# A change to a kernel

A Trainium2 kernel in Tile. Each change is traced through the code before it is run; then its result is given, and at the end why.

## The inputs

From the reference program:

~~~python
D_MODEL = 1024
BATCH = 1
SEQ = 256
DEPTH = 2
CHUNK = 64
Q_BLOCK = 128
NORM_EPS = 1e-6
POOL_WIDTH = D_MODEL // 4
POOL_GROUPS = 4
POOL_GROUP_DIM = POOL_WIDTH // POOL_GROUPS
POOL_WINDOWS = (2, 4, 8, 16)
CONV_WIDTH = D_MODEL // 4
CONV_K = 3
SGU_WIDTH = D_MODEL // 4
SGU_GROUPS = 4
SGU_GROUP_DIM = SGU_WIDTH // SGU_GROUPS
SGU_SEG = 128
DIFF_HEADS = 4
DIFF_QK_DIM = 64
DIFF_V_DIM = 2 * DIFF_QK_DIM
ATTN_WIDTH = DIFF_HEADS * DIFF_V_DIM
REL_BUCKETS = 32
REL_MAX_DIST = 128
N_SOFTMAX_MAPS = 2 * DIFF_HEADS
N_BRANCH = 4
D_FF = 2816
N_EXPERTS = 8
TOP_K = 2
D_FF_EXPERT = 3584
N_DENSE = (DEPTH + 1) // 2
N_MOE = DEPTH // 2
OFF_POOL = 0
OFF_CONV = OFF_POOL + POOL_WIDTH
OFF_SGU = OFF_CONV + 3 * CONV_WIDTH
OFF_ATTN = OFF_SGU + 2 * SGU_WIDTH
OFF_GATE = OFF_ATTN + 3 * ATTN_WIDTH
IN_COLS = OFF_GATE + N_BRANCH * D_MODEL
kernel_name = "hybrid_pool_conv_sgu_diffattn_moe"
~~~

The reference program's inputs, by name, type and shape:

~~~text
x: float32 [1, 256, 1024]
rel_bias: float32 [32, 8]
norm1_g: float32 [2, 1024]
w_in: float32 [2, 1024, 7168]
pool_w: float32 [2, 4, 64, 64]
pool_scale: float32 [2, 256]
conv_w: float32 [2, 3, 256]
sgu_ln_g: float32 [2, 256]
sgu_w: float32 [2, 4, 128, 128]
sgu_b: float32 [2, 4, 128]
q_norm_g: float32 [2, 64]
k_norm_g: float32 [2, 64]
diff_lambda: float32 [2, 4, 64]
subln_g: float32 [2, 128]
w_branch_pool: float32 [2, 256, 1024]
w_branch_conv: float32 [2, 256, 1024]
w_branch_sgu: float32 [2, 256, 1024]
w_branch_attn: float32 [2, 512, 1024]
w_out: float32 [2, 1024, 1024]
norm2_g: float32 [2, 1024]
ffn_w_gate_up: float32 [1, 1024, 5632]
ffn_w_down: float32 [1, 2816, 1024]
router_w: float32 [1, 1024, 8]
moe_w_gate_up: float32 [1, 8, 1024, 7168]
moe_w_down: float32 [1, 8, 3584, 1024]
~~~

## The kernel

This version passes the check below. Parts that the changes do not touch are left out, as marked.

~~~python
import math
from contextlib import ExitStack
import numpy as np
import concourse.bass as bass
import concourse.tile as tile
from concourse import mybir
from concourse._compat import with_exitstack
F32 = mybir.dt.float32
F32R = mybir.dt.float32r
I32 = mybir.dt.int32
U32 = mybir.dt.uint32
AF = mybir.ActivationFunctionType
OP = mybir.AluOpType
AX = mybir.AxisListType
S = 256
D = 1024
# ... lines 17 to 22 left out
NE = 8
EPS = 1e-6
NEG = -1e30
# ... lines 26 to 29 left out
def trunk(ctx: ExitStack, tc: tile.TileContext, x, rel_bias, norm1_g, w_in, pool_w, pool_scale,
# ... lines 31 to 35 left out
    mm = nc.tensor.matmul
    V = nc.vector
    A = nc.scalar
    const = ctx.enter_context(tc.tile_pool(name="const", bufs=1))
    rawp = ctx.enter_context(tc.tile_pool(name="raw", bufs=RAW_BUFS))
    hlp = ctx.enter_context(tc.tile_pool(name="hl", bufs=HL_BUFS))
    psm = ctx.enter_context(tc.tile_pool(name="psm", bufs=4, space=bass.MemoryType.PSUM))
    dram = ctx.enter_context(tc.tile_pool(name="scratch", bufs=1, space=bass.MemoryType.DRAM))
# ... lines 44 to 51 left out
    for l in range(2):
        def gates(b):
            return [cols(w_in[l], OFF_GATE + b * D + 256 * i) for i in range(4)]
        def projection(w):
            return [rows(w[l], 256 * i) for i in range(w.shape[1] // 256)]
# ... lines 57 to 85 left out
    raw = {}
    def prep(u):
# ... lines 88 to 91 left out
            raw[i] = rawp.tile([128, a, c], F32, tag="raw", name="raw")
# ... lines 93 to 101 left out
        A.copy(h, t)
        V.tensor_sub(lo, t, h.bitcast(F32))
        ready[u] = (h, lo)
    def nxt():
# ... lines 106 to 110 left out
        return ready.pop(u)
    def mm3(o, lh, ll, rh, rl, start, stop):
        mm(o, lh, rh, start=start, stop=False, skip_group_check=True)
        mm(o, lh, rl, start=False, stop=False, skip_group_check=True)
        mm(o, ll, rh, start=False, stop=stop, skip_group_check=True)
    loaded = {"set": None}
    TANH_SETS = ("exp_and_others", "gelu_and_others", "silu_and_others")
    def act_set(*names):
        if loaded["set"] not in names:
            A.preload_act_table_set(names[0])
# ... lines 121 to 123 left out
    def bank(tag="mm"):
        return (psm if tag == "mm" else psa["p"]).tile([128, 512], F32, tag=tag, name=tag)
    vrow = const.tile([128, 128], F32, name="vrow")
    nc.gpsimd.memset(vrow, 0.0)
    A.dma_start(vrow[0:16], norm1_g.rearrange("l (k p) -> (l k) p", p=128))
    A.dma_start(vrow[16:32], norm2_g.rearrange("l (k p) -> (l k) p", p=128))
    A.dma_start(vrow[32:36], pool_scale.rearrange("l (k p) -> (l k) p", p=128))
    A.dma_start(vrow[36:48], conv_w.rearrange("l j (k p) -> (l j k) p", p=128))
    A.dma_start(vrow[48:50], subln_g)
    for h in range(2):
        A.dma_start(vrow[50:52, h * 64:h * 64 + 64], q_norm_g)
        A.dma_start(vrow[52:54, h * 64:h * 64 + 64], k_norm_g)
    jp = const.tile([128, 128], F32, name="jp")
    nc.gpsimd.iota(jp, pattern=[[1, 128]], base=0, channel_multiplier=-1,
                   allow_small_or_imprecise_dtypes=True)
    ident = const.tile([128, 128], F32, name="ident")
    V.tensor_scalar(ident, jp, 0.0, None, op0=OP.is_equal)
    ones = const.tile([128, 128], F32, name="ones")
    V.memset(ones, 1.0)
    epsc = const.tile([128, 1], F32, name="epsc")
    V.memset(epsc, EPS)
    hT = const.tile([128, KT, S], F32, name="hT")
    cv = const.tile([128, 128], F32, name="cv")
    g2c = cv[:, 24:32]
    dense = ExitStack()
    dw = dense.enter_context(tc.tile_pool(name="dense", bufs=1))
    psa["p"] = dense.enter_context(tc.tile_pool(name="psa", bufs=4, space=bass.MemoryType.PSUM))
    xt = dw.tile([128, 2, D], F32, tag="merged", name="xt")
    x2 = x[0].rearrange("(i p) d -> p i d", p=128)
    for i in range(2):
        nc.sync.dma_start(xt[:, i], x2[:, i])
    for i in range(2):
        for half in range(2):
            ps = bank()
            for j in range(4):
                nc.tensor.transpose(ps[:, j * 128:j * 128 + 128],
                                    xt[:, i, (half * 4 + j) * 128:(half * 4 + j + 1) * 128], ident)
            V.tensor_copy(hT[:, half * 4:half * 4 + 4, i * 128:i * 128 + 128],
                          ps.rearrange("p (k t) -> p k t", k=4))
# ... lines 163 to 178 stand in the diff
        return ps.rearrange("p (n t) -> p n t", n=2)
    def newton(r, r0, v, t):
# ... lines 181 to 196 stand in the diff
    def norm_in(b, g):
        for k in (2 * b, 2 * b + 1):
            A.activation(xh[:, k], hT[:, k], AF.Copy, scale=g[:, k:k + 1])
            V.scalar_tensor_tensor(xl[:, k], hT[:, k], g[:, k:k + 1], xh[:, k].bitcast(F32),
                                   op0=OP.mult, op1=OP.subtract)
    def norm_sq():
        for b in range(4):
            sqs[b] = work(b)
            A.activation(sqs[b], hT[:, 2 * b:2 * b + 2], AF.Square)
# ... lines 206 to 221 stand in the diff
            for kk in range(4):
                k = half * 4 + kk
                for n in range(2):
                    c = slice(n * 128, n * 128 + 128)
                    mm3(ps[:, n * S:n * S + S], h[:, kk, c], lo[:, kk, c], xh[:, k], xl[:, k],
                        k == 0 and n == 0, k == KT - 1)
    def tm_block(ps):
        for half in range(2):
            h, lo = nxt()
            for kk in range(4):
# ... lines 232 to 236 left out
    def row_block(accs, yh, yl, k0, first, last, hook=None):
        def part(b, k, w):
            for n in range(2):
                c = slice((2 * b + n) * 128, (2 * b + n + 1) * 128)
                mm3(accs[b][:, n * S:n * S + S], w[0][:, 0, c], w[1][:, 0, c], yh[:, k0 + k], yl[:, k0 + k],
                    first and n == 0 and k == 0, last and k == 1)
        w = [nxt(), nxt()]
        for b in range(4):
            for k in range(2):
                part(b, k, w[k])
            if hook:
                hook(b)
    for b in range(4):
        norm_in(b, cv[:, 0:8])
    norm_sq()
    bias = dw.tile([128, 8, 256], F32, name="bias")
    def make_bias():
        oneh = dw.tile([32, 384], F32, tag="at", name="oneh")
# ... lines 255 to 262 stand in the diff
        ps = bank()
        mm(ps[0:8, :384], rbt, oneh, start=True, stop=True)
        vb = dw.tile([8, 384], F32, tag="e", name="vb")
        V.tensor_copy(vb, ps[0:8, :384])
        sc = dram.tile([8, 384], F32, name="relb")
        nc.gpsimd.dma_start(sc, vb)
        tmp = dw.tile([128, 8, 256], F32, tag="merged", name="brev")
        for m in range(8):
# ... lines 271 to 282 stand in the diff
        g1 = cv[:, l * 8:l * 8 + 8]
        psc = cv[:, 32 + 2 * l:34 + 2 * l]
        cw = cv[:, 36 + 6 * l:42 + 6 * l]
        small = {}
        def loads():
            pw = dw.tile([128, 2, 128], F32, name="pw")
            nc.gpsimd.memset(pw, 0.0)
            for t in range(2):
                for s in range(2):
                    nc.gpsimd.dma_start(pw[s * 64:s * 64 + 64, t, s * 64:s * 64 + 64], pool_w[l, 2 * t + s])
            sw = dw.tile([128, 4, 128], F32, name="sw")
            nc.gpsimd.dma_start(sw, sgu_w[l].rearrange("g p q -> p g q"))
            lg = dw.tile([128, 256], F32, name="lg")
            nc.gpsimd.dma_start(lg, bass.AP(tensor=sgu_ln_g.tensor, offset=sgu_ln_g.offset + l * 256,
                                            ap=[[0, 128], [1, 256]]))
            sb = dw.tile([128, 2, 128], F32, name="sb")
            for t in range(2):
                for s in range(2):
                    nc.gpsimd.dma_start(sb[s * 64:s * 64 + 64, t],
                                        bass.AP(tensor=sgu_b.tensor,
                                                offset=sgu_b.offset + (l * 4 + 2 * t + s) * 128,
                                                ap=[[0, 64], [1, 128]]))
            dl = dw.tile([128, 4, 64], F32, name="dl")
            nc.gpsimd.dma_start(dl, bass.AP(tensor=diff_lambda.tensor, offset=diff_lambda.offset + l * 256,
                                            ap=[[0, 128], [64, 4], [1, 64]]))
            small.update(pw=pw, sw=sw, lg=lg, sb=sb, dl=dl)
        def prepare():
            dl = small["dl"]
            pr = dw.tile([128, 2, 64], F32, name="dlp")
            sm = dw.tile([128, 2], F32, name="dls")
            lam = dw.tile([128, 1], F32, name="lam")
            V.tensor_mul(pr, dl[:, 0:4:2], dl[:, 1:4:2])
            V.tensor_reduce(sm, pr, axis=AX.X, op=OP.add)
            act_set(LN_EXP, "exp_and_others")
            A.activation(sm, sm, AF.Exp)
            V.scalar_tensor_tensor(lam, sm[:, 0:1], lam_init, sm[:, 1:2], op0=OP.add, op1=OP.subtract)
            qg = dw.tile([128, 1], F32, name="qg")
            V.tensor_scalar(qg, cv[:, 50 + l:51 + l], 0.125, None, op0=OP.mult)
            sg = dw.tile([128, 1], F32, name="sg")
            V.tensor_scalar(sg, cv[:, 48 + l:49 + l], 1.0 - lam_init, None, op0=OP.mult)
            small.update(lam=lam, qg=qg, sg=sg)
        def sgu_weights():
            ps = bank()
            for g in range(4):
                nc.tensor.transpose(ps[:, g * 128:g * 128 + 128], small["sw"][:, g], ident)
            wt = dw.tile([128, 4, 128], F32, name="wt")
            V.tensor_copy(wt, ps.rearrange("p (g q) -> p g q", g=4))
            nc.gpsimd.affine_select(wt, wt, pattern=[[0, 4], [1, 128]], compare_op=OP.is_ge, fill=0.0,
                                    base=0, channel_multiplier=-1)
            small["wt"] = wt
        q = dw.tile([128, 8, S], F32, name="q")
        va = dw.tile([128, 2, 512], F32, name="va")
# ... lines 335 to 361 stand in the diff
        att = {}
        halves = ((0, 256), (256, 384))
        def att_s(h, m):
            def f():
                if m == 0:
                    att[h] = (dw.tile([128, 2, 384], F32, tag="e", name="e"),
                              dw.tile([128, 2, 2], F32, tag="mx", name="mx", bufs=2),
                              dw.tile([128, 2, 2], F32, tag="sm", name="sm", bufs=2))
                e, mx, sm = att[h]
                ps = bank()
                r = slice(m * 64, m * 64 + 64)
                mm(ps[:, 0:256], q[r, h, 128:256], q[r, 4 + h, :], start=True, stop=True)
                mm(ps[:, 256:384], q[r, h, 0:128], q[r, 4 + h, 0:128], start=True, stop=True)
                V.tensor_add(e[:, m, 0:256], ps[:, 0:256], bias[:, 2 * h + m])
                V.tensor_add(e[:, m, 256:384], ps[:, 256:384], bias[:, 2 * h + m, 128:256])
                act_set("exp_and_others")
                for i, (a, z) in enumerate(halves):
                    V.tensor_reduce(mx[:, m, i:i + 1], e[:, m, a:z], axis=AX.X, op=OP.max, negate=True)
                    A.activation(e[:, m, a:z], e[:, m, a:z], AF.Exp, bias=mx[:, m, i:i + 1],
                                 accum_out=sm[:, m, i:i + 1])
            return f
        def att_d(h):
            def f():
                e, mx, sm = att[h]
                V.reciprocal(sm, sm)
                V.tensor_scalar(sm[:, 1], sm[:, 1], small["lam"], None, op0=OP.mult)
                for i, (a, z) in enumerate(halves):
                    V.tensor_scalar(e[:, 1, a:z], e[:, 1, a:z], sm[:, 1, i:i + 1], None, op0=OP.mult)
                for i, (a, z) in enumerate(halves):
                    V.scalar_tensor_tensor(e[:, 0, a:z], e[:, 0, a:z], sm[:, 0, i:i + 1], e[:, 1, a:z],
                                           op0=OP.mult, op1=OP.subtract)
                att[h] = e
            return f
        def att_t(h):
            def f():
                e = att[h]
                ps = bank()
                for j, c in enumerate((256, 0, 128)):
                    nc.tensor.transpose(ps[:, j * 128:j * 128 + 128], e[:, 0, c:c + 128], ident)
                at = dw.tile([128, 384], F32, tag="at", name="at")
                A.copy(at, ps[:, :384])
                att[h] = at
# ... lines 404 to 430 stand in the diff
        def split(key, src):
            ys[key] = (dw.tile([128, 2, S], F32R, tag="ysh", name="ysh"),
                       dw.tile([128, 2, S], F32R, tag="ysl", name="ysl"))
            A.copy(ys[key][0], src)
            V.tensor_sub(ys[key][1], src, ys[key][0].bitcast(F32))
        def pool_evac(ps):
            for i, n in enumerate(("pa", "p2", "p4")):
                w[n] = work(i, 16)
                nc.gpsimd.memset(w[n][:, :, 0:16], 0.0)
            V.tensor_mul(w["pa"][:, :, 16:], v2(ps), bc2(rb))
        def pool_sums():
# ... lines 442 to 444 left out
            pd = w["pd"] = work(3)
            def take(part, t, src, win):
                V.tensor_mul(pd[part, t, 0:16], src[part, t, 16:32], count[part, t])
                V.scalar_tensor_tensor(pd[part, t, 16:], src[part, t, 32:], 1.0 / win, pa[part, t, 32:],
                                       op0=OP.mult, op1=OP.subtract)
            V.tensor_add(p2[:, :, 16:], pa[:, :, 16:], pa[:, :, 15:e - 1])
            take(lo, 0, p2, 2)
            V.tensor_add(p4[:, :, 16:], p2[:, :, 16:], p2[:, :, 14:e - 2])
            take(hi, 0, p4, 4)
            V.tensor_add(p2[:, 1, 16:], p4[:, 1, 16:], p4[:, 1, 12:e - 4])
            take(lo, 1, p2, 8)
            V.tensor_add(p4[:, 1, 16:], p2[:, 1, 16:], p2[:, 1, 8:e - 8])
            take(hi, 1, p4, 16)
            V.tensor_sub(pd[:, :, 0:16], pd[:, :, 0:16], pa[:, :, 16:32])
        def pool_mix():
            ps = bank()
# ... lines 461 to 476 stand in the diff
        def conv_mix():
            cc, cz = w["cc"], w["cz"]
            for t in range(2):
                V.tensor_scalar(cc[:, t], cz[:, t, 0:S], cw[:, t:t + 1], None, op0=OP.mult)
                V.scalar_tensor_tensor(cc[:, t], cz[:, t, 1:S + 1], cw[:, 2 + t:3 + t], cc[:, t],
                                       op0=OP.mult, op1=OP.add)
                V.scalar_tensor_tensor(cc[:, t], cz[:, t, 2:S + 2], cw[:, 4 + t:5 + t], cc[:, t],
                                       op0=OP.mult, op1=OP.add)
            V.tensor_mul(cc, cc, w["cb"])
        vs = dw.tile([128, 4, 2], F32, name="vs")
        def u_evac(ps):
            u = w["u"] = work(0)
            V.tensor_mul(u, v2(ps), bc2(rb))
            act_set("gelu_and_others")
            A.activation(u, u, AF.Gelu)
        def v_evac(ps):
# ... lines 493 to 499 stand in the diff
            V.tensor_scalar(vs[:, 0], vs[:, 0], 1.0 / 256, None, op0=OP.mult)
            s = work(2)
# ... lines 502 to 510 stand in the diff
            ps = bank()
            for t in range(2):
                for s in range(2):
                    g = 2 * t + s
                    for n in range(2):
                        mm(ps[s * 64:s * 64 + 64, t * S + n * 128:t * S + n * 128 + 128],
                           vn[:, n, g * 64:g * 64 + 64], small["wt"][:, g], start=True, stop=True)
            sv = work(3)
            for t in range(2):
                V.tensor_add(sv[:, t].rearrange("p (n q) -> p n q", n=2),
                             ps[:, t * S:t * S + S].rearrange("p (n q) -> p n q", n=2),
                             small["sb"][:, t:t + 1, :].to_broadcast([128, 2, 128]))
            V.tensor_mul(u, u, sv)
        acc = {}
        def project(yh, yl, n):
            acc["p"] = [bank("ac") for _ in range(4)]
            for j in range(n):
                row_block(acc["p"], yh, yl, 2 * j, j == 0, j == n - 1)
        def gate_evac(b, j):
# ... lines 530 to 546 stand in the diff
            V.tensor_sub(xl[:, 2 * j:2 * j + 2], m, xh[:, 2 * j:2 * j + 2].bitcast(F32))
# ... lines 548 to 593 stand in the diff
        for f in (pool_evac, conv_b, conv_c, conv_h):
            block(f)
        project(*ys["a"], 1)
        after()
        gates(0)
        block(u_evac)
        block(v_evac, tm_block)
        project(*ys["b"], 1)
        after()
        gates(1)
        project(*ys["c"], 1)
        after()
        gates(2)
        assert not side, side
        project(yd, ydl, 2)
        gates(3)
        for j in range(1, 4):
            merged_split(j)
        accs = [bank() for _ in range(4)]
        for j in range(4):
            row_block(accs, xh, xl, 2 * j, j == 0, j == 3, residual(accs, 0.5, done) if j == 3 else None)
    def residual(accs, scale, done):
        def f(b):
            V.scalar_tensor_tensor(hT[:, 2 * b:2 * b + 2], v2(accs[b]), scale, hT[:, 2 * b:2 * b + 2],
                                   op0=OP.mult, op1=OP.add)
            done(b)
# ... lines 620 to 624 left out
            if b == 3:
                norm_in(3, g)
                norm_sq()
        return done
    def ffn(done):
        n = D_FF // 256
        accs = [bank("ac") for _ in range(4)]
        act = {}
        for j in range(n + 1):
            if j < n:
# ... lines 635 to 648 stand in the diff
                al = dw.tile([128, 2, S], F32R, tag=("ysh", "ysl")[j % 2], name="al")
                A.copy(ah, tu)
                V.tensor_sub(al, tu, ah.bitcast(F32))
                act[j] = (ah, al)
            if j:
                row_block(accs, *act.pop(j - 1), 0, j == 1, j == n, residual(accs, 1.0, done) if j == n else None)
    token_mix(0, then_norm(cv[:, 16:24]))
    ffn(then_norm(cv[:, 8:16]))
    moe = ctx.enter_context(ExitStack())
    rwg = const.tile([128, KT, NE], F32, name="rwg")
    nc.gpsimd.dma_start(rwg, router_w[0].rearrange("(k p) e -> p k e", p=128))
    V.tensor_mul(rwg, rwg, g2c[:, :, None].to_broadcast([128, KT, NE]))
    iota8 = const.tile([128, NE], F32, name="iota8")
    nc.gpsimd.iota(iota8, pattern=[[1, NE]], base=0, channel_multiplier=0, allow_small_or_imprecise_dtypes=True)
    tri = const.tile([128, 128], F32, name="tri")
    V.tensor_scalar(tri, jp, 0.0, None, op0=OP.is_gt)
    slots = const.tile([128, 128], F32, name="slots")
    nc.gpsimd.iota(slots, pattern=[[1, 128]], base=0, channel_multiplier=0, allow_small_or_imprecise_dtypes=True)
    ssq = const.tile([128, 2, 2], F32, name="ssq")
    th = const.tile([128, 2, D], F32R, tag="xh", name="th")
    tl = const.tile([128, 2, D], F32R, tag="xl", name="tl")
    tok = {}
    def logits(b):
        if b == 0:
            tok["l"] = bank("ac")
        for k in (2 * b, 2 * b + 1):
            for i in range(2):
                mm(tok["l"][:, i * 8:i * 8 + 8], hT[:, k, i * 128:i * 128 + 128], rwg[:, k],
                   start=(i == 0 and k == 0), stop=(k == KT - 1), skip_group_check=True)
    def to_tokens(half):
        for i in range(2):
            ps = tok[half, i] = bank("ac" if i + 2 * half < 3 else "mm")
            for j in range(4):
                nc.tensor.transpose(ps[:, j * 128:j * 128 + 128],
                                    hT[:, half * 4 + j, i * 128:i * 128 + 128], ident)
    def tok_split(half, i):
        ps = tok.pop((half, i))
        c = slice(half * 512, half * 512 + 512)
        A.copy(th[:, i, c], ps)
        V.tensor_sub(tl[:, i, c], ps, th[:, i, c].bitcast(F32))
        s = dw.tile([128, 2, S], F32, tag=f"w{i}", name="tsq")
        A.activation(s.rearrange("p n t -> p (n t)"), ps, AF.Square, accum_out=ssq[:, half, i:i + 1])
# ... lines 691 to 701 left out
    lg = const.tile([128, 2, NE], F32, name="lg")
    V.tensor_copy(lg, tok["l"][:, 0:16].rearrange("p (i e) -> p i e", i=2))
    top = const.tile([128, 2, 8], F32, name="top")
    idx = const.tile([128, 2, 8], U32, name="idx")
    idf = const.tile([128, 2, 2], F32, name="idf")
    msk = const.tile([128, 2, 2, NE], F32, name="msk")
    M = const.tile([128, 2, NE], F32, name="M")
    for i in range(2):
        V.max(top[:, i], lg[:, i, 0:8])
        V.max_index(idx[:, i], top[:, i], lg[:, i, 0:8])
    V.tensor_copy(idf, idx[:, :, 0:2])
    for i in range(2):
        V.tensor_tensor(msk[:, i], iota8[:, None, :].to_broadcast([128, 2, NE]),
                        idf[:, i, :, None].to_broadcast([128, 2, NE]), op=OP.is_equal)
    V.tensor_add(M, msk[:, :, 0], msk[:, :, 1])
    pp = bank()
    tok_split(1, 0)
    mm(pp[:, 0:8], tri, M[:, 0], start=True, stop=False, skip_group_check=True)
    mm(pp[:, 8:16], ones, M[:, 0], start=False, stop=False, skip_group_check=True)
    mm(pp[:, 8:16], tri, M[:, 1], start=False, stop=True, skip_group_check=True)
    posm = const.tile([128, 2, NE], F32, name="posm")
    V.tensor_scalar(posm, M, -4096.0, 4096.0, op0=OP.mult, op1=OP.add)
# ... lines 724 to 726 left out
    md = moe.enter_context(tc.tile_pool(name="moe", bufs=1, reuse_waits="tile"))
    psy = moe.enter_context(tc.tile_pool(name="psy", bufs=2, space=bass.MemoryType.PSUM))
    sel = {}
    def one_hot(p, src):
        s = md.tile([128, 2, 256], F32R, tag="sel", name="sel", bufs=2)
# ... lines 732 to 737 left out
    def gather(p):
        s = sel[p]
        XH[p] = md.tile([128, KT, 256], F32R, tag="gxh", name="gxh", bufs=2)
        XL[p] = md.tile([128, KT, 256], F32R, tag="gxl", name="gxl", bufs=2)
        for kk in range(4):
            gather_part(p, kk)
    def gather_part(p, kk):
        s = sel[p]
        ps = bank()
        for n in range(2):
# ... lines 748 to 750 left out
            for i in range(2):
                mm(o, th[:, i, c], s[:, i], start=(n == 0 and i == 0), stop=False, skip_group_check=True)
                mm(o, tl[:, i, c], s[:, i], start=False, stop=(i == 1), skip_group_check=True)
        for n in range(2):
            k = 2 * kk + n
            o = ps[:, n * 256:n * 256 + 256]
            A.activation(XH[p][:, k], o, AF.Copy, scale=g2c[:, k:k + 1])
            V.scalar_tensor_tensor(XL[p][:, k], o, g2c[:, k:k + 1], XH[p][:, k].bitcast(F32),
                                   op0=OP.mult, op1=OP.subtract)
# ... lines 760 to 764 left out
    V.tensor_scalar(st[:, 0], st[:, 7], 1.0 / D, EPS, op0=OP.mult, op1=OP.add)
    act_set(LN_EXP)
    A.activation(st[:, 1], st[:, 0], AF.Ln)
    A.activation(st[:, 1], st[:, 1], AF.Exp, scale=-0.5)
    newton(st[:, 2], st[:, 1], st[:, 0], st[:, 3])
    V.tensor_sub(st[:, 4], top[:, :, 1], top[:, :, 0])
    V.tensor_mul(st[:, 4], st[:, 4], st[:, 2])
    A.activation(st[:, 4], st[:, 4], AF.Exp)
    V.tensor_scalar(st[:, 5], st[:, 4], 1.0, None, op0=OP.add)
    V.reciprocal(st[:, 5], st[:, 5])
    V.tensor_mul(st[:, 6], st[:, 4], st[:, 5])
    for i in range(2):
        V.tensor_copy(tab[:, i, :, 0], st[:, 2, i:i + 1].to_broadcast([128, NE]))
        V.tensor_scalar(tab[:, i, :, 1], msk[:, i, 0], st[:, 5, i:i + 1], None, op0=OP.mult)
        V.scalar_tensor_tensor(tab[:, i, :, 1], msk[:, i, 1], st[:, 6, i:i + 1], tab[:, i, :, 1],
                               op0=OP.mult, op1=OP.add)
    slot_rw = {}
    ST = {}
    def pair_meta(p):
        s = sel[p]
        sf = s.bitcast(F32)
        ps = psy.tile([128, 512], F32, tag="tr", name="tr")
        rw = md.tile([128, 2, 2], F32, tag="rw", name="rw", bufs=2)
        for a in range(2):
            for i in range(2):
                mm(ps[:, 2 * a:2 * a + 2], sf[:, i, a * 128:a * 128 + 128], tab[:, i, 2 * p + a],
                   start=(a == 0 and i == 0), stop=(i == 1), skip_group_check=True)
        V.tensor_copy(rw, ps[:, 0:4].rearrange("p (a c) -> p a c", a=2))
        ps = psy.tile([128, 512], F32, tag="tr", name="tr")
        for a in range(2):
            for i in range(2):
                nc.tensor.transpose(ps[:, a * 256 + i * 128:a * 256 + i * 128 + 128],
                                    sf[:, i, a * 128:a * 128 + 128], ident)
        t = md.tile([128, 2, 256], F32R, tag="selt", name="selt", bufs=2)
        A.copy(t, ps.rearrange("p (a t) -> p a t", a=2))
# ... lines 800 to 803 left out
    mm(pc[:, 0:8], ones, M[:, 0], start=True, stop=False)
    mm(pc[:, 0:8], ones, M[:, 1], start=False, stop=True)
# ... lines 806 to 809 left out
    h2 = md.tile([128, 2, D], F32, name="h2")
    acts = {}
    yacc = {}
    def up(e, meta=None):
# ... lines 814 to 816 left out
        for w in range(2):
            ps = bank()
# ... lines 819 to 824 left out
            if w == 0:
                if meta:
                    meta()
                tg = md.tile([128, 512], F32, tag="tg", name="tg", bufs=2)
                act_set("silu_and_others")
                A.activation(tg, ps, AF.Silu, scale=slot_rw[e][:, 0:1])
        ta = md.tile([128, 512], F32, tag="ta", name="ta", bufs=2)
        V.scalar_tensor_tensor(ta, res[1], slot_rw[e][:, 0:1], tg, op0=OP.mult, op1=OP.mult)
        return ta
    def flip_act(ta):
        ps = psy.tile([128, 512], F32, tag="tr", name="tr")
        for j in range(4):
            nc.tensor.transpose(ps[:, j * 128:j * 128 + 128], ta[:, j * 128:j * 128 + 128], ident)
        ah = md.tile([128, 4, 128], F32R, tag="ah", name="ah", bufs=2)
        al = md.tile([128, 4, 128], F32R, tag="al", name="al", bufs=2)
        A.copy(ah, ps.rearrange("p (j t) -> p j t", j=4))
        V.tensor_sub(al, ps.rearrange("p (j t) -> p j t", j=4), ah.bitcast(F32))
        return ah, al
    def down(e, j, ah, al):
        if j == 0:
            yacc[e] = [psy.tile([128, 512], F32, tag=f"y{n}", name="y", bufs=1) for n in range(2)]
# ... lines 846 to 852 left out
    def y_out(e):
        w = slot_rw[e][:, 1:2]
        yh = md.tile([128, D], F32R, tag="yh", name="yh")
        yl = md.tile([128, D], F32R, tag="yl", name="yl")
        for n in range(2):
            c = slice(n * 512, n * 512 + 512)
            A.activation(yh[:, c], yacc[e][n], AF.Copy, scale=w)
            V.scalar_tensor_tensor(yl[:, c], yacc[e][n], w, yh[:, c].bitcast(F32),
                                   op0=OP.mult, op1=OP.subtract)
        YS[e] = (yh, yl)
    def scatter(e, parts=(0, 1)):
        yh, yl = YS[e]
        for n in parts:
            for i in range(2):
                c = slice(n * 512, n * 512 + 512)
                ps = psy.tile([128, 512], F32, tag="tr", name="tr")
                mm(ps, ST[e][:, i * 128:i * 128 + 128], yh[:, c], start=True, stop=False)
                mm(ps, ST[e][:, i * 128:i * 128 + 128], yl[:, c], start=False, stop=True)
                V.tensor_add(h2[:, i, c], h2[:, i, c], ps)
    o2 = out[0].rearrange("(i p) d -> p i d", p=128)
    def experts(src):
        for i in range(NG + 1):
# ... lines 875 to 877 left out
            if i == 0 and src is posm:
                nc.gpsimd.tensor_add(h2, th.bitcast(F32), tl.bitcast(F32))
            if i:
                e1, j1 = divmod(i - 1, GE)
                down(e1, j1, *acts.pop(i - 1))
# ... lines 883 to 888 left out
            if e % 2 == 1 and e + 1 < NE and i < NG:
                p = e // 2 + 1
                if j == 2:
                    sel[p] = one_hot(p, src)
                    XH[p] = md.tile([128, KT, 256], F32R, tag="gxh", name="gxh", bufs=2)
                    XL[p] = md.tile([128, KT, 256], F32R, tag="gxl", name="gxl", bufs=2)
# ... lines 895 to 905 left out
    with tc.If(over > 128):
        expert_blocks()
        pos2 = md.tile([128, 2, NE], F32, name="pos2")
        V.tensor_scalar(pos2, posm, -128.0, None, op0=OP.add)
# ... lines 910 to 932 left out
def kernel(**inputs):
# ... lines 934 to 939 left out
    for name, a in given.items():
        a = np.ascontiguousarray(a)
        arrays[f"in_{name}_dram"] = a
        args.append(nc.dram_tensor(f"in_{name}_dram", a.shape, mybir.dt.from_np(a.dtype), kind="ExternalInput").ap())
    for i, (shape, dtype) in enumerate(_OUTS):
        args.append(nc.dram_tensor(f"out_{i}_dram", shape, mybir.dt.from_np(np.dtype(dtype)),
                                   kind="ExternalOutput").ap())
# ... lines 947 to 950 left out
~~~

## The check

Each version is built for the chip and then run in the instruction-level simulator with its race detector on. The run must end, and the outputs must be finite and agree with the reference within bounds. A version can fail by a data race, a semaphore race, a deadlock, NaN or inf, wrong values, a read of memory that it has not written, or a refusal by the build. The simulator fills memory that was never written with NaN and refuses most reads of bytes that still belong to an earlier tile. Tile gives a tile its slot at its first write; tiles of one tag take their slots in the order in which the code first writes them, while other ready work may be reordered; a deadlock over slots is found when the kernel is built.

## Change 1, to the kernel above

~~~diff
--- before.py
+++ after.py
@@ -163,16 +163,15 @@
     ps = bank()
     nc.tensor.transpose(ps[:, :128], vrow, ident)
     V.tensor_copy(cv, ps[:, :128])
-    bd64 = const.tile([128, 128], F32, name="bd64")
-    V.memset(bd64, 0.0)
-    V.memset(bd64[0:64, 0:64], 1.0)
-    V.memset(bd64[64:128, 64:128], 1.0)
+    pair = const.tile([128, 2], F32, name="pair")
+    V.memset(pair, 0.0)
+    V.memset(pair[0:64, 0:1], 1.0)
+    V.memset(pair[64:128, 1:2], 1.0)
     count = const.tile([128, 2, 16], F32, name="count")
     nc.gpsimd.dma_start(count, c_count)
     xh = const.tile([128, KT, S], F32R, tag="xh", name="xh")
     xl = const.tile([128, KT, S], F32R, tag="xl", name="xl")
     rb = dw.tile([128, S], F32, name="rb")
-    rtok = dw.tile([128, 2], F32, name="rtok")
     def bc2(t):
         return t[:, None, :].to_broadcast([128, 2, S])
     def v2(ps):
@@ -181,16 +180,24 @@
         V.scalar_tensor_tensor(t, v, -0.5, r0, op0=OP.mult, op1=OP.mult)
         V.tensor_mul(t, t, r0)
         V.scalar_tensor_tensor(r, t, 1.5, r0, op0=OP.add, op1=OP.mult)
-    def rstd(r, ss, n):
-        shape = list(r.shape)
-        v = dw.tile(shape, F32, tag="rv", name="rv")
-        y = dw.tile(shape, F32, tag="ry", name="ry")
-        t = dw.tile(shape, F32, tag="rt", name="rt")
-        V.tensor_scalar(v, ss, 1.0 / n, EPS, op0=OP.mult, op1=OP.add)
+    def rs_begin(name, ss, n, r2=None):
+        shape = list(ss.shape)
+        v = dw.tile(shape, F32, tag=name + "v", name=name + "v")
+        y = dw.tile(shape, F32, tag=name + "y", name=name + "y")
+        t = dw.tile(shape, F32, tag=name + "t", name=name + "t")
+        r = dw.tile(shape, F32, tag=name + "r", name=name + "r")
+        if r2 is None:
+            V.tensor_scalar(v, ss, 1.0 / n, EPS, op0=OP.mult, op1=OP.add)
+        else:
+            V.tensor_mul(v, ss, r2)
+            V.tensor_scalar(v, v, 1.0 / n, EPS, op0=OP.mult, op1=OP.add)
         act_set(LN_EXP)
         A.activation(y, v, AF.Ln)
         A.activation(y, y, AF.Exp, scale=-0.5)
-        newton(r, y, v, t)
+        return r, y, v, t
+    def rs_end(rs):
+        newton(*rs)
+        return rs[0]
     def work(i, pad=0):
         return dw.tile([128, 2, S + pad], F32, tag=f"w{i}", name=f"w{i}")
     sqs = {}
@@ -206,16 +213,19 @@
             if b % 2:
                 V.tensor_add(sqs[b], sqs[b], sqs[b - 1])
         V.tensor_add(sqs[3], sqs[3], sqs[1])
-    def norm_r():
-        ps = bank()
-        for n in range(2):
-            mm(ps[:, :S], ones, sqs[3][:, n], start=(n == 0), stop=(n == 1))
-        rstd(rb, ps[:, :S], D)
-    def norm_t():
+    nr = {}
+    def norm_a():
         ps = bank()
         for i in range(2):
-            mm(ps[:, i:i + 1], rb[0:1, i * 128:i * 128 + 128], ones[0:1, 0:1], start=True, stop=True)
-        V.tensor_copy(rtok, ps[:, :2])
+            for n in range(2):
+                mm(ps[:, i:i + 1], sqs[3][:, n, i * 128:i * 128 + 128], ones[:, 0:1], start=(n == 0), stop=(n == 1))
+        nr["rs"] = rs_begin("n", ps[:, 0:2], D)
+        nr["tok"] = rs_end(nr["rs"])
+    def norm_b():
+        ps = bank()
+        for i in range(2):
+            nc.tensor.transpose(ps[:, i * 128:i * 128 + 128], nr["tok"][:, i:i + 1].to_broadcast([128, 128]), ident)
+        V.tensor_copy(rb, ps[:, 0:S])
     def cm_block(ps):
         for half in range(2):
             h, lo = nxt()
@@ -255,8 +265,8 @@
         nc.gpsimd.dma_start(oneh, c_bucket)
         rbt = dw.tile([32, 8], F32, name="rbt")
         nc.gpsimd.dma_start(rbt, rel_bias)
-        flip = dw.tile([128, 128], F32, tag="o", name="flip")
-        jq = dw.tile([128, 128], F32, tag="osq", name="jq")
+        flip = dw.tile([128, 128], F32, tag="osq1", name="flip")
+        jq = dw.tile([128, 128], F32, tag="osq0", name="jq")
         nc.gpsimd.iota(jq, pattern=[[1, 128]], base=-127, channel_multiplier=1,
                        allow_small_or_imprecise_dtypes=True)
         V.tensor_scalar(flip, jq, 0.0, None, op0=OP.is_equal)
@@ -271,12 +281,14 @@
             src = bass.AP(tensor=sc.tensor, offset=sc.offset + m * 384, ap=[[1, 128], [1, 256]])
             nc.gpsimd.dma_start(tmp[:, m], src)
         return flip, tmp
-    def place_bias(flip, tmp):
-        for p in range(4):
+    def place_bias(p):
+        def f():
+            flip, tmp = flip_tmp
             ps = bank()
             mm(ps, flip, tmp[:, 2 * p:2 * p + 2].rearrange("p m k -> p (m k)"), start=True, stop=True)
-            V.tensor_copy(bias[:, 2 * p:2 * p + 2], ps.rearrange("p (m k) -> p m k", m=2))
-        V.memset(bias[0:64, :, 192:256], NEG)
+            A.copy(bias[:, 2 * p:2 * p + 2], ps.rearrange("p (m k) -> p m k", m=2))
+            nc.gpsimd.memset(bias[0:64, 2 * p:2 * p + 2, 192:256], NEG)
+        return f
     flip_tmp = make_bias()
     def token_mix(l, done):
         lam_init = 0.8 - 0.6 * math.exp(-0.3 * l)
@@ -335,27 +347,49 @@
         qsq = {}
         def qk_evac(b):
             def f(ps):
-                V.tensor_mul(q[:, 2 * b:2 * b + 2], v2(ps), bc2(rb))
-                s = work(b)
-                A.activation(s, q[:, 2 * b:2 * b + 2], AF.Square)
-                qsq[b] = s
-            return f
-        def qk_norm(b):
+                A.copy(q[:, 2 * b:2 * b + 2], v2(ps))
+                qsq[b] = work(b)
+                A.activation(qsq[b], v2(ps), AF.Square)
+            return f
+        def qk_ss(w):
             def f():
                 ps = bank()
-                for n in range(2):
-                    mm(ps[:, n * S:n * S + S], bd64, qsq[b][:, n], start=True, stop=True)
-                r = dw.tile([128, 512], F32, tag="rr", name="qr")
-                rstd(r, ps, 64)
-                g = small["qg"] if b < 2 else cv[:, 52 + l:53 + l]
-                V.scalar_tensor_tensor(q[:, 2 * b:2 * b + 2], q[:, 2 * b:2 * b + 2], g, v2(r),
-                                       op0=OP.mult, op1=OP.mult)
+                for t in range(4):
+                    for i in range(2):
+                        mm(ps[:, i * 8 + 2 * t:i * 8 + 2 * t + 2],
+                           qsq[2 * w + t // 2][:, t % 2, i * 128:i * 128 + 128], pair, start=True, stop=True)
+                r2 = dw.tile([128, 2], F32, name="r2")
+                V.tensor_mul(r2, nr["tok"], nr["tok"])
+                qsq["rs", w] = rs_begin("q", ps[:, 0:16].rearrange("p (i g) -> p i g", i=2), 64,
+                                        r2[:, :, None].to_broadcast([128, 2, 8]))
+            return f
+        def qk_r(w):
+            def f():
+                r = rs_end(qsq["rs", w])
+                V.tensor_mul(r, r, nr["tok"][:, :, None].to_broadcast([128, 2, 8]))
+                x = qsq["r", w] = dw.tile([128, 2, 8, 64], F32, tag="ot", name="rx")
+                for i in range(2):
+                    A.copy(x[:, i], r[:, i, :, None].to_broadcast([128, 8, 64]))
+            return f
+        def qk_norm(w):
+            def f():
+                g = small["qg"] if w == 0 else cv[:, 52 + l:53 + l]
+                r = qsq["r", w]
+                for b in (2 * w, 2 * w + 1):
+                    ps = bank()
+                    for n in range(2):
+                        t = 2 * (b - 2 * w) + n
+                        for i in range(2):
+                            nc.tensor.transpose(ps[:, n * S + i * 128:n * S + i * 128 + 128],
+                                                r[:, i, 2 * t:2 * t + 2].rearrange("p g c -> p (g c)"), ident)
+                    V.scalar_tensor_tensor(q[:, 2 * b:2 * b + 2], q[:, 2 * b:2 * b + 2], g, v2(ps),
+                                           op0=OP.mult, op1=OP.mult)
             return f
         def va_evac(b):
             def f(ps):
                 for i in range(2):
                     A.activation(va[:, i, b * 256:b * 256 + 256], ps[:, i * S:i * S + S], AF.Copy,
-                                 scale=rtok[:, i:i + 1])
+                                 scale=nr["tok"][:, i:i + 1])
             return f
         yd = dw.tile([128, 4, S], F32R, name="yd")
         ydl = dw.tile([128, 4, S], F32R, name="ydl")
@@ -404,27 +438,45 @@
             return f
         def att_o(h):
             def f():
+                if h == 0:
+                    att["o"] = dw.tile([128, 4, S], F32, tag="ot", name="ot")
+                ot = att["o"]
                 at = att[h]
                 ps = bank()
                 c = slice(h * 128, h * 128 + 128)
                 mm(ps[:, 0:256], va[:, 0, c], at[:, 0:256], start=True, stop=False, skip_group_check=True)
                 mm(ps[:, 128:256], va[:, 1, c], at[:, 256:384], start=False, stop=True, skip_group_check=True)
-                o = dw.tile([128, S], F32, tag="o", name="o")
-                s = dw.tile([128, S], F32, tag="osq", name="osq")
-                A.copy(o, ps[:, :S])
+                s = dw.tile([128, S], F32, tag=f"osq{h % 2}", name="osq")
+                A.copy(ot[:, h], ps[:, :S])
                 A.activation(s, ps[:, :S], AF.Square)
-                att[h] = (o, s)
-            return f
-        def att_n(h):
+                att[h] = s
+            return f
+        def att_ss(p):
             def f():
-                o, s = att.pop(h)
                 ps = bank()
-                mm(ps[:, :S], ones, s, start=True, stop=True)
-                r = dw.tile([128, S], F32, tag="rr", name="or")
-                rstd(r, ps[:, :S], 128)
-                V.scalar_tensor_tensor(o, o, small["sg"], r, op0=OP.mult, op1=OP.mult)
-                A.copy(yd[:, h], o)
-                V.tensor_sub(ydl[:, h], o, yd[:, h].bitcast(F32))
+                for a in range(2):
+                    for i in range(2):
+                        mm(ps[:, 2 * a + i:2 * a + i + 1], att[2 * p + a][:, i * 128:i * 128 + 128], ones[:, 0:1],
+                           start=True, stop=True)
+                att["rs"] = rs_begin("o", ps[:, 0:4], 128)
+            return f
+        def att_r():
+            att["r"] = rs_end(att["rs"])
+        def att_n(p):
+            def f():
+                ps = bank()
+                for a in range(2):
+                    for i in range(2):
+                        nc.tensor.transpose(ps[:, a * S + i * 128:a * S + i * 128 + 128],
+                                            att["r"][:, 2 * a + i:2 * a + i + 1].to_broadcast([128, 128]), ident)
+                o = att["o"][:, 2 * p:2 * p + 2]
+                V.scalar_tensor_tensor(o, o, small["sg"], v2(ps), op0=OP.mult, op1=OP.mult)
+            return f
+        def att_split(p):
+            def f():
+                o, h = att["o"][:, 2 * p:2 * p + 2], yd[:, 2 * p:2 * p + 2]
+                A.copy(h, o)
+                V.tensor_sub(ydl[:, 2 * p:2 * p + 2], o, h.bitcast(F32))
             return f
         w = {}
         ys = {}
@@ -461,16 +513,15 @@
             for t in range(2):
                 mm(ps[:, t * S:t * S + S], small["pw"][:, t], w["pd"][:, t], start=True, stop=True)
             for t in range(2):
-                V.tensor_scalar(w["pd"][:, t], ps[:, t * S:t * S + S], psc[:, t:t + 1], None, op0=OP.mult)
-            split("a", w["pd"])
+                A.activation(w["pd"][:, t], ps[:, t * S:t * S + S], AF.Copy, scale=psc[:, t:t + 1])
         def conv_b(ps):
-            w["cb"] = work(0)
+            w["cb"] = work(4)
             V.tensor_mul(w["cb"], v2(ps), bc2(rb))
         def conv_c(ps):
-            w["cc"] = work(1)
+            w["cc"] = work(5)
             V.tensor_mul(w["cc"], v2(ps), bc2(rb))
         def conv_h(ps):
-            cz = w["cz"] = work(2, 16)
+            cz = w["cz"] = work(6, 16)
             nc.gpsimd.memset(cz[:, :, 0:2], 0.0)
             V.tensor_mul(cz[:, :, 2:2 + S], v2(ps), bc2(rb))
             V.tensor_mul(cz[:, :, 2:2 + S], cz[:, :, 2:2 + S], w["cc"])
@@ -493,7 +544,7 @@
             vn = w["vn"] = work(1)
             act_set("gelu_and_others")
             for i in range(2):
-                A.activation(vn[:, i], ps[:, i * S:i * S + S], AF.Gelu, scale=rtok[:, i:i + 1],
+                A.activation(vn[:, i], ps[:, i * S:i * S + S], AF.Gelu, scale=nr["tok"][:, i:i + 1],
                              accum_out=vs[:, 0, i:i + 1])
         def v_norm():
             vn = w["vn"]
@@ -502,9 +553,12 @@
             for i in range(2):
                 V.tensor_scalar(vn[:, i], vn[:, i], vs[:, 0, i:i + 1], None, op0=OP.subtract)
                 A.activation(s[:, i], vn[:, i], AF.Square, accum_out=vs[:, 1, i:i + 1])
-            rstd(vs[:, 2], vs[:, 1], 256)
+        def v_rs():
+            w["rs"] = rs_begin("v", vs[:, 1], 256)
+        def v_scale():
+            vn, r = w["vn"], rs_end(w["rs"])
             for i in range(2):
-                V.scalar_tensor_tensor(vn[:, i], vn[:, i], vs[:, 2, i:i + 1], small["lg"],
+                V.scalar_tensor_tensor(vn[:, i], vn[:, i], r[:, i:i + 1], small["lg"],
                                        op0=OP.mult, op1=OP.mult)
         def sgu_mix():
             vn, u = w["vn"], w["u"]
@@ -530,17 +584,19 @@
             def f(ps):
                 if b == 0 and j == 0:
                     acc["m"] = dw.tile([128, KT, S], F32, tag="merged", name="merged")
-                g = dw.tile([128, 2, S], F32, tag="gate", name="gate", bufs=2)
-                m = acc["m"][:, 2 * j:2 * j + 2]
+                g = acc["g"] = dw.tile([128, 2, S], F32, tag="gate", name="gate", bufs=2)
                 V.tensor_mul(g, v2(ps), bc2(rb))
                 act_set(*TANH_SETS)
                 A.activation(g, g, AF.Tanh, scale=0.5)
-                if b == 0:
-                    V.scalar_tensor_tensor(m, g, 1.0, v2(acc["p"][j]), op0=OP.add, op1=OP.mult)
-                else:
-                    V.scalar_tensor_tensor(g, g, 1.0, v2(acc["p"][j]), op0=OP.add, op1=OP.mult)
-                    V.tensor_add(m, m, g)
-            return f
+            return f
+        def gate_merge(b, j):
+            g = acc["g"]
+            m = acc["m"][:, 2 * j:2 * j + 2]
+            if b == 0:
+                V.scalar_tensor_tensor(m, g, 1.0, v2(acc["p"][j]), op0=OP.add, op1=OP.mult)
+            else:
+                V.scalar_tensor_tensor(g, g, 1.0, v2(acc["p"][j]), op0=OP.add, op1=OP.mult)
+                V.tensor_add(m, m, g)
         def merged_split(j):
             m = acc["m"][:, 2 * j:2 * j + 2]
             A.copy(xh[:, 2 * j:2 * j + 2], m)
@@ -548,46 +604,58 @@
         side = {}
         def at(i, *fs):
             side.setdefault(i, []).extend(fs)
-        for b in range(4):
-            at(b + 2, qk_norm(b))
+        at(2, qk_ss(0))
+        at(3, qk_r(0))
+        at(4, qk_norm(0), qk_ss(1))
+        at(5, qk_r(1), sgu_weights)
+        at(6, qk_norm(1), pool_sums)
+        at(8, pool_mix)
+        at(9, lambda: split("a", w["pd"]))
+        at(10, conv_mix)
+        at(11, lambda: split("b", w["cc"]))
+        at(16, v_norm)
+        at(17, v_rs)
+        at(18, v_scale)
+        at(19, sgu_mix)
+        at(20, lambda: split("c", w["u"]))
         if l == 0:
-            at(6, lambda: place_bias(*flip_tmp))
-        at(5, sgu_weights)
-        at(6, pool_sums)
-        at(8, pool_mix)
-        at(10, conv_mix)
-        at(12, lambda: split("b", w["cc"]))
-        at(16, v_norm)
-        at(18, sgu_mix)
-        at(19, lambda: split("c", w["u"]))
-        for h in range(4):
-            at(7 + 4 * h, att_s(h, 0))
-            at(8 + 4 * h, att_s(h, 1))
-            at(9 + 4 * h, att_d(h))
-            at(10 + 4 * h, att_t(h))
-            at(11 + 4 * h, att_o(h))
-            at(12 + 4 * h, att_n(h))
+            for p in range(4):
+                at((3, 4, 5, 7)[p], place_bias(p))
+        for h, i in enumerate((7, 11, 15, 18)):
+            at(i, att_s(h, 0))
+            at(i + 1, att_s(h, 1))
+            at(i + 2, att_d(h))
+            at(i + 3, att_t(h))
+            at(i + 4, att_o(h))
+        for p, i in enumerate((17, 23)):
+            at(i, att_ss(p))
+            at(i + 1, att_r)
+            at(i + 2, att_n(p))
+            at(i + 3, att_split(p))
+        for i in side:
+            side[i].sort(key=lambda f: 0 if "att_t" in f.__qualname__ else 1)
         n = 0
         def after():
             nonlocal n
             for f in side.pop(n, []):
                 f()
             n += 1
-        def block(f, kind=cm_block, first=()):
+        def block(f, kind=cm_block, first=(), last=()):
             ps = bank()
             kind(ps)
             for s in first:
                 s()
             f(ps)
             after()
+            for s in last:
+                s()
         def gates(b):
             for j in range(4):
-                block(gate_evac(b, j), first=[lambda: merged_split(0)] if b == 3 and j == 3 else ())
-        block(qk_evac(0), first=(norm_r,))
-        norm_t()
-        loads()
-        prepare()
-        for b in range(1, 4):
+                block(gate_evac(b, j), first=[lambda: merged_split(0)] if b == 3 and j == 3 else (),
+                      last=[lambda: gate_merge(b, j)])
+        block(qk_evac(0), last=(norm_a, loads, prepare))
+        block(qk_evac(1), last=(norm_b,))
+        for b in range(2, 4):
             block(qk_evac(b))
         for b in range(2):
             block(va_evac(b), tm_block)
@@ -635,14 +703,19 @@
                 pg = bank()
                 cm_block(pg)
                 if j == 0:
-                    norm_r()
+                    norm_a()
                 tg = work(j % 2)
                 tu = work(2 + j % 2)
-                V.tensor_mul(tg, v2(pg), bc2(rb))
                 act_set("silu_and_others")
-                A.activation(tg, tg, AF.Silu)
+                if j:
+                    V.tensor_mul(tg, v2(pg), bc2(rb))
+                    A.activation(tg, tg, AF.Silu)
                 pu = bank()
                 cm_block(pu)
+                if j == 0:
+                    norm_b()
+                    V.tensor_mul(tg, v2(pg), bc2(rb))
+                    A.activation(tg, tg, AF.Silu)
                 V.tensor_mul(tu, v2(pu), bc2(rb))
                 V.tensor_mul(tu, tu, tg)
                 ah = dw.tile([128, 2, S], F32R, tag="gate", name="ah", bufs=2)
~~~

### Trace

1. Hunks in order.
- `bd64` gives way to `pair` [128,2], and `rtok` goes.
- `rstd` is split into `rs_begin`, which makes tiles under tags `name + "v"`, `"y"`, `"t"` and `"r"`, and `rs_end`.
- `norm_r`/`norm_t` become `norm_a`/`norm_b`, through PSUM tag "mm".
- `flip`/`jq` move to tags "osq1"/"osq0".
- `place_bias` runs per pair, with an ACT copy and a GpSimd memset.
- `qk_evac` stores raw products. `qk_ss` and `qk_r` are new, `qk_norm` is rewritten, and `rx` [128,2,8,64] has tag "ot".
- `att_o` puts all heads in `att["o"]` [128,4,256], tag "ot". `att_ss`, `att_r`, `att_n` and `att_split` work on pairs.
- `pool_mix` scales on ACT, and the conv tiles move to w4, w5 and w6.
- `v_norm` is cut into three, and `gate_evac` into evac and merge.
- The side schedule is renumbered, `block` gains `last`, and the ffn's first trip is reordered.

2. Is `norm_a` sound? `mm(ps[:, i:i + 1], sqs[3][:, n, ...], ones[:, 0:1], ...)` gives [128 tokens, 1]. Column 0 runs n=0 then n=1 before column 1 starts. The second `start` clears written bits over the bank, not data, as the Trainium skill's PSUM page states, so column 0 survives. Tiles nv, ny, nt and nr are [128,2]. `newton(*rs)` gets (r, y, v, t), which matches `newton(r, r0, v, t)`.

3. `norm_b` transposes a [128,1] column broadcast to 128 columns, giving ps[j, token] = r[token], which is what `rb` held. Its first reader is `pool_evac`, block 6, and `norm_b` runs after block 1. In the ffn the banks are pg, norm_a, pu and norm_b: four slots of "mm", and none needs a fifth before pg is read.

4. Is the q/k arithmetic the same? With raw products, v = ss·tok²/64 + eps and r = rsqrt(v)·tok. In `qk_ss`, t=0..3 takes `qsq[2w + t//2][:, t % 2]` into columns i*8+2t and the next. `qk_norm` uses t = 2(b−2w)+n for q tile 2b+n, the same index. The transposed [128, (2 64)] puts group g on partitions 64g to 64g+63, which agrees with `pair`.
`qk_ss(0)` at 2 follows evacs 0 and 1, and `qk_ss(1)` at 4 follows evacs 2 and 3. `sqs[3]` in w3 is read by `norm_a` after block 0, before evac 3 reuses w3. Values hold.

5. Side counter. Blocks 0 to 3 are q/k, 4 and 5 va, 6 to 9 pool and conv; 10 is project a, 11 to 14 gates(0), 15 u, 16 v, 17 project b, 18 to 21 gates(1), 22 project c, 23 to 26 gates(2). The last entry is `att_split(1)` at 26, so the assert finds `side` empty. `split("a")` at 9 precedes project a, `split("c")` at 20 precedes project c, and `v_norm` at 16 follows `v_evac` in block 16.

6. Bias tiles: `place_bias` runs at 3, 4, 5 and 7. Index 7's list has `place_bias(3)` before `att_s(0, 0)`. Flip (osq1) is last read at 7, and `att_o(1)` writes osq1 at 15. brev ("merged") is last read at 7, before gate_evac(0,0) at 11. These reuses run forward.

7. Which generated tags meet explicit ones? "n" gives nv, ny, nt, nr; "q" gives qv, qy, qt, qr; "v" gives vv, vy, vt, vr; "o" gives ov, oy, ot and or. `t = dw.tile(shape, F32, tag=name + "t", ...)` under `rs_begin("o", ps[:, 0:4], 128)` therefore has tag "ot". That is also the tag of `att["o"] = dw.tile([128, 4, S], F32, tag="ot", name="ot")` and of `rx`. Pool `dw` has `bufs=1` and none of these calls passes `bufs`, so all share one slot.

8. Does the order of use make the sharing harmless? For `rx`, yes: w=0 is written at 3 and read at 4, w=1 is written at 5 and read at 6, and `att["o"]` is first written at 11 by `A.copy(ot[:, h], ps[:, :S])`.
For the scratch `t`, the tile call is in `att_ss(0)` at 17, but its first write is in `newton`, called by `att_r` at 18. By then `att["o"]` holds the slot (heads 0 and 1 written at 11 and 15). It is still to be written by `att_o(2)` at 19 and `att_o(3)` at 22, read and rewritten by `att_n(0)` at 19 and `att_n(1)` at 25, and read by `att_split` at 20 and 26.

9. Can `t` get the slot? The slot is freed only after every accessor of `att["o"]` has run. One accessor is `att_n(0)`'s `V.scalar_tensor_tensor(o, o, small["sg"], v2(ps), ...)`. Its ps is the transpose of `att["r"]`, the result of `newton`. `newton` ends with `V.scalar_tensor_tensor(r, t, 1.5, r0, ...)`, which reads `t`. So t's first write waits for the release of `att["o"]`, the release waits for `att_n(0)`, and `att_n(0)` waits for t. The cycle closes inside one pair and no reordering opens it, since each link is a data or slot dependency.

10. Could a second buffer or an early release break the cycle? `dw` is opened with `bufs=1`, and `att["o"]` really is used after 18 by printed lines, so a release before them would not be valid.

11. Remaining places. `gate_merge` reads `acc["g"]` right after its own block, before the next gate overwrites the entry. The bias memset by GpSimd is in SBUF, which is legal. w4 to w6 add space, but the total cannot be formed from the printed lines.

12. Weighing: the arithmetic, shapes and schedule hold, and the one fault is certain on every schedule. The "ot" scratch of the attention norm waits on the single slot of `att["o"]`, which waits on that scratch. The forecast is a slot deadlock found when the kernel is built, in the first token mix at `att_r` for pair 0.

Verdict before the run: it deadlocks (chance of passing: 4 in 100).

### Result

The version deadlocked.

~~~text
DeadlockException: Deadlock detected!
Tile sb_5198 (needed by I-5199, InstDMACopy from kernel.py::313) is waiting for a slot of tag 'sb' (without tag= or offset=, a tile's tag is its name) of pool 'dense' (bufs=1); all of that tag's slots are held by sb_303.
Tile ot_1651 (needed by I-1742, InstTensorScalarPtr from kernel.py::180) is waiting for a slot of tag 'ot' (without tag= or offset=, a tile's tag is its name) of pool 'dense' (bufs=1); all of that tag's slots are held by ot_1177.
Tile raw_2205 (needed by I-2206, InstDMACopy from kernel.py::96) is waiting for a slot of tag 'raw' (without tag= or offset=, a tile's tag is its name) of pool 'raw' (bufs=6); all of that tag's slots are held by raw_1748, raw_1846, raw_1922, raw_1995, raw_2060, raw_2137.
If the tiles on a line above must be live at the same time, raise bufs= for their tag or give some of them another tag.
  line 1020, in kernel: with tile.TileContext(nc) as tc:
~~~

## Trying a fix

Step 9 found this fault. In the second line, ot_1651 is the attention scratch that I-1742, the first operation of `newton` at kernel.py::180, must write; its holder, ot_1177, is `att["o"]`. The sb and raw waits are likely consequences. The scratch needs its own tag.

~~~diff
--- before.py
+++ after.py
@@ -459,5 +459,5 @@
                         mm(ps[:, 2 * a + i:2 * a + i + 1], att[2 * p + a][:, i * 128:i * 128 + 128], ones[:, 0:1],
                            start=True, stop=True)
-                att["rs"] = rs_begin("o", ps[:, 0:4], 128)
+                att["rs"] = rs_begin("on", ps[:, 0:4], 128)
             return f
         def att_r():
~~~

The attention scratch now has tags onv, ony, ont and onr, which meet no printed tag, so `newton` no longer waits for `att["o"]` and the cycle is gone. The slots of `rx` and `att["o"]` are reused only forward. The cost is one more small slot. What remains is the space for that slot, or a fault that the deadlock hid, such as a broadcast transpose operand; both seem less likely than a pass. Chance of passing: 87 in 100.

The patched version passed the check.

The pass confirms the forecast: the deadlock is gone, and the sb and raw waits went with it. Neither fault that the forecast feared appeared, though the patched version was not run on a chip. The patch cures the fault and adds no ordering. It keeps the whole change and gives up only one more small slot. The printed lines show no second clash between a generated tag and a literal one.

## Why change 1 failed

The rule that decides the case is Tile's: tiles of one tag share its `bufs` slots, and a slot frees only after all accessors of its tile have run. A tile that an accessor of the holder depends on cannot wait for the holder's one slot.

Before the change the scratch had the literal tag "rt" and the head's result had "o", so the two never met.

On a chip. The build stops while the instructions are being ordered, so no program exists and nothing reaches a chip.

The trace in hindsight. The forecast of a deadlock was right. Steps 7 and 9 decided it, and both hold. The recount of the side entries agrees: `att_o` falls at 11, 15, 19 and 22, and `att_r` at 18 and 24. The pass of the patched version settles the doubt of step 11 about the space for w4 to w6, and, for the check, the arithmetic and schedule of steps 2 to 6.

To carry over. When a helper builds pool tags from a name argument, spell out every tag that its calls produce and compare them with the literal tags of the same pool. Where two meet, count the tiles that can hold the tag's `bufs` slots when the newcomer is first written. If they hold them all, check whether the accessors that must run before a slot frees depend on the newcomer.
